# A change to a kernel

A Trainium2 kernel in raw Bass. Each change is traced through the code before it is run; then its result is given, and at the end why.

## The inputs

From the reference program:

~~~python
D_MODEL = 1024
BATCH = 1
SEQ = 256
DEPTH = 2
N_HEADS = 8
QK_NOPE_DIM = 64
QK_ROPE_DIM = 32
V_HEAD_DIM = 64
Q_LORA_RANK = 384
KV_LORA_RANK = 256
ROPE_THETA = 10000.0
Q_BLOCK = 128
CONV_CHANNELS = 512
CONV_WIDTH = 31
POOL_WINDOWS = (2, 4, 8, 16)
POOL_GROUPS = 4
POOL_CHANNELS = 512
POOL_GROUP_DIM = POOL_CHANNELS // POOL_GROUPS
N_BRANCHES = 3
D_FF = -(-8 * D_MODEL // (3 * 256)) * 256
EPS = 1e-6
IN_WIDTHS = (Q_LORA_RANK, KV_LORA_RANK, QK_ROPE_DIM, 2 * CONV_CHANNELS, POOL_CHANNELS, N_BRANCHES * D_MODEL)
D_IN = sum(IN_WIDTHS)
kernel_name = "hybrid_mla_conformer_pool_gated_block"
_drawn_inputs = setup_inputs
def setup_inputs(seed: int = 0) -> dict:
    key = jax.random.key(seed)
    ks = jax.random.split(key, 32)
    L, D = DEPTH, D_MODEL
    def dense(k, shape, fan_in):
        return jax.random.normal(k, shape, jnp.float32) * fan_in ** -0.5
    def gain(k, shape):
        return 1.0 + 0.02 * jax.random.normal(k, shape, jnp.float32)
    x = jax.random.normal(ks[0], (BATCH, SEQ, D), jnp.float32)
    offsets = jax.random.randint(ks[1], (BATCH, 1), 0, 4096, dtype=jnp.int32)
    positions = offsets + jnp.arange(SEQ, dtype=jnp.int32)[None, :]
    return {
        "x": x,
        "positions": positions,
        "mix_norm_pre": gain(ks[2], (L, D)),
        "w_in": dense(ks[3], (L, D, D_IN), D),
        "q_norm": gain(ks[4], (L, Q_LORA_RANK)),
        "w_uq": dense(ks[5], (L, Q_LORA_RANK, N_HEADS * (QK_NOPE_DIM + QK_ROPE_DIM)), Q_LORA_RANK),
        "kv_norm": gain(ks[6], (L, KV_LORA_RANK)),
        "w_uk": dense(ks[7], (L, KV_LORA_RANK, N_HEADS * QK_NOPE_DIM), KV_LORA_RANK),
        "w_uv": dense(ks[8], (L, KV_LORA_RANK, N_HEADS * V_HEAD_DIM), KV_LORA_RANK),
        "w_attn_o": dense(ks[9], (L, N_HEADS * V_HEAD_DIM, D), N_HEADS * V_HEAD_DIM),
        "conv_w": dense(ks[10], (L, CONV_WIDTH, CONV_CHANNELS), CONV_WIDTH),
        "conv_b": 0.02 * jax.random.normal(ks[11], (L, CONV_CHANNELS), jnp.float32),
        "conv_ln_g": gain(ks[12], (L, CONV_CHANNELS)),
        "conv_ln_b": 0.02 * jax.random.normal(ks[13], (L, CONV_CHANNELS), jnp.float32),
        "w_conv_o": dense(ks[14], (L, CONV_CHANNELS, D), CONV_CHANNELS),
        "pool_w": dense(ks[15], (L, POOL_GROUPS, POOL_GROUP_DIM, POOL_GROUP_DIM), POOL_GROUP_DIM),
        "pool_scale": 1.0 + 0.1 * jax.random.normal(ks[16], (L, POOL_CHANNELS), jnp.float32),
        "w_pool_o": dense(ks[17], (L, POOL_CHANNELS, D), POOL_CHANNELS),
        "w_mix_o": dense(ks[18], (L, D, D), D),
        "mix_norm_post": gain(ks[19], (L, D)),
        "ffn_norm_pre": gain(ks[20], (L, D)),
        "w_gate": dense(ks[21], (L, D, D_FF), D),
        "w_up": dense(ks[22], (L, D, D_FF), D),
        "w_down": dense(ks[23], (L, D_FF, D), D_FF),
        "ffn_norm_post": gain(ks[24], (L, D)),
    }
def setup_inputs(seed=0):
    import zlib
    import numpy as np
    out = dict(_drawn_inputs(seed))
    spreads = {}
    factors = {'q_norm': 8.0,
     'kv_norm': 8.0,
     'conv_ln_g': 12.088,
     'conv_ln_b': 21.094,
     'ffn_norm_post': 3.576,
     'pool_scale': 3.719}
    for name, (base, spread) in spreads.items():
        noise = np.random.default_rng([zlib.crc32(name.encode()), seed]).standard_normal(out[name].shape)
        drawn = base * np.exp(spread * noise) if base else spread * noise
        out[name] = __import__('jax').numpy.asarray(drawn.astype(out[name].dtype))
    for name, factor in factors.items():
        out[name] = (out[name] * factor).astype(out[name].dtype)
    return out
~~~

## The kernel

This version passes the check below. Parts that the changes do not touch are left out, as marked.

~~~python
from contextlib import ExitStack
import concourse.bass as bass
import numpy as np
from concourse import mybir
F32 = mybir.dt.float32
F32R = mybir.dt.float32r
I32 = mybir.dt.int32
ALU = mybir.AluOpType
ACT = mybir.ActivationFunctionType
AX_X = mybir.AxisListType.X
P = 128
LAYERS, SEQ, D = 2, 256, 1024
TOK = SEQ // P
KD = D // P
# ... lines 15 to 19 left out
CT = CONV // P
# ... lines 21 to 23 left out
EPS = 1e-6
# ... lines 25 to 41 left out
POOL_LO = {(l, u) for l in range(LAYERS) for u in (U_FFN, U_FFN + 1)}
POOL_LO |= {(l, u) for l in range(1, LAYERS) for u in (0, 1)}
# ... lines 44 to 52 left out
PAIR = (("G", "CQ", "Q", "K", "GATE0", "GATE2", "GATE4", "POOLO", "ATTNO", "CONVO", "MIX",
         "F0", "F1", "F2", "F3", "F4", "FL", "DOWN"),
        ("A", "CKV", "POOL", "V", "GATE1", "GATE3", "GATE5", "POOLO", "ATTNO", "CONVO", "MIX",
         "F0", "F1", "F2", "F3", "F4", "DOWN"))
WIDE = ("MIX", "DOWN")
WARM = 6
LAST_UNIT = (
    {"G": 3, "CQ": 11, "Q": 18, "K": 23, "GATE0": 28, "GATE2": 36, "GATE4": 44, "POOLO": 50, "ATTNO": 54,
     "CONVO": 58, "MIX": 68, "F0": 72, "F1": 80, "F2": 88, "F3": 96, "F4": 104, "FL": 112, "DOWN": 134},
# ... lines 62 to 66 left out
    before = PAIR[pair][:PAIR[pair].index(use)]
# ... lines 68 to 81 left out
R_X, R_CQ, R_CKV, R_MIX, R_F, R_DOWN, NSTAT = 0, 2, 4, 6, 8, 10, 12
STAT_WIDTH = [D, D, Q_RANK, Q_RANK, KV_RANK, KV_RANK, D, D, D, D, D, D]
# ... lines 84 to 92 left out
def turned_at(i):
    hp, at = divmod(i - 5, 4)
    return 2 * hp + at if i >= 5 and hp < HEADS // 2 and at < 2 else None
# ... lines 96 to 106 left out
def build(nc, W, pool_w, par_d, const_d, gain_d, x_d, xc_d, pos_d, out_d):
    with ExitStack() as ctx:
        def sb(name, shape, dt=F32):
            return ctx.enter_context(nc.sbuf_tensor(name, shape, dt))
        def sem(name):
            return ctx.enter_context(nc.semaphore(name))
        raw = sb("raw", [P, RING, WU])
        w_hi = sb("w_hi", [P, RING, WU], F32R)
        w_lo = sb("w_lo", [P, RING, WU], F32R)
        pw_sb = sb("pw_sb", [P, 4 * P])
        x = sb("x_sb", [P, TOK, D])
        xT_hi = sb("xT_hi", [P, KD, SEQ], F32R)
        xT_lo = sb("xT_lo", [P, KD, SEQ], F32R)
        hT_hi = sb("hT_hi", [P, FT, SEQ], F32R)
        hT_lo = sb("hT_lo", [P, FT, SEQ], F32R)
        gain = sb("gain", [P, D])
        const = sb("const", [P, NCONST])
        par = sb("par", [P, LAYERS, NPAR])
        sg = sb("sg", [P, TOK, 512])
        u_hc = sb("u_hc", [P, 2, TOK, 512])
        hcT = sb("hcT", [P, CT, TAPS - 1 + SEQ])
        cacc = sb("cacc", [P, CT, SEQ])
        gates = sb("gates", [P, TOK, 3 * D])
        qk = sb("qk", [P, 2, TOK, HEADS * QK])
        v_sb = sb("v_sb", [P, TOK, HEADS * VDIM])
        diag = sb("diag", [P, SEQ])
        cos2 = sb("cos2", [P, TOK, ROPE])
        sin2 = sb("sin2", [P, TOK, ROPE])
        ang = sb("ang", [P, 6, TOK, HR])
        pos_i = sb("pos_i", [P, TOK], I32)
        pos_f = sb("pos_f", [P, TOK])
        ssq = sb("ssq", [P, LAYERS * NSTAT])
        mean2 = sb("mean2", [P, LAYERS * NSTAT])
        rstd_all = sb("rstd", [P, LAYERS * NSTAT])
        cvar = sb("cvar", [P, TOK])
# ... lines 142 to 152 stand in the diff
        pT = [qk_flat[:, 1536 + 768 * b:1536 + 768 * (b + 1)] for b in range(2)] + [
            buf[:, H_CONV + CT:H_CONV + CT + 3, :].bitcast(F32).rearrange("p k n -> p (k n)") for buf in (hT_hi, hT_lo)]
        junk = qk_flat[:, 0:D]
        pooled = sg[:, :, :].rearrange("p t n -> p (t n)").rearrange("p (g n) -> p g n", g=4)
        u_sb, hc = u_hc[:, 0], u_hc[:, 1]
        q_t = gates[:, :, 2 * D:3 * D].rearrange("p t (h s) -> p t h s", h=HEADS)
        k_t = u_hc[:, :, :, :].rearrange("p b c (t h j) -> p (b c) t h j", t=TOK, h=HEADS)
        turned_q = [gates[:, i // 2, 512 * (i % 2):512 * (i % 2 + 1)] for i in range(QK // BLK)]
        turned_k = [gates[:, 0, D:D + 512], gates[:, 1, D:D + 512], gates[:, 0, D + 512:2 * D]]
        placed_q = [qk_flat[:, 512 * i:512 * (i + 1)] for i in range(QUADS - 1)] + [gates[:, 1, 512:1024]]
        turned_r, placed_r = u_sb[:, 0, :], u_sb[:, 1, :]
        rope_a, rope_b = hc[:, 0, :], hc[:, 1, :]
        xc = hc[:, :, :].rearrange("p t n -> p (t n)").rearrange("p (c n) -> p c n", c=CT)
        sq = sg[:, :, :].rearrange("p t n -> p (t n)").rearrange("p (c n) -> p c n", c=CT)
        hid = u_sb
        x_cols = gates[:, :, 2 * D - KD:3 * D]
# ... lines 169 to 174 stand in the diff
        mask = const[:, K_MASK:K_MASK + SEQ]
        acc = ctx.enter_context(nc.psum_tensor("acc", [P, 4, 512], F32))
        tp = ctx.enter_context(nc.psum_tensor("tp", [P, 2, 512], F32))
        misc = ctx.enter_context(nc.psum_tensor("misc", [P, 2, 512], F32))
        raw_in = [sem(f"raw_in{s}") for s in range(RING)]
        first_in = [sem(f"first_in{h}") for h in range(2)]
        halves_in = [sem(f"halves_in{h}") for h in range(2)]
# ... lines 182 to 206 left out
        half_set = sem("half_set")
        rhalf_done = sem("rhalf_done")
        x_ready = [sem(f"x_ready{t}") for t in range(TOK)]
        ssq_done = sem("ssq_done")
        r_done = sem("r_done")
        mean_done = sem("mean_done")
        gain_in = sem("gain_in")
        pw_in = sem("pw_in")
        yg_done = sem("yg_done")
        half_full = sem("half_full")
        last_silu = sem("last_silu")
        turn_done = sem("turn_done")
        place_in = sem("place_in")
        hid_hi = sem("hid_hi")
# ... lines 221 to 226 stand in the diff
        k_roped = sem("k_roped")
        k_nope = sem("k_nope")
        r_turned = sem("r_turned")
        r_out = sem("r_out")
        r_in = sem("r_in")
        r_hi = sem("r_hi")
# ... lines 233 to 260 left out
        stored = sem("stored")
        between_p = [nc.dram_tensor(f"between_p{n}", (QUADS, P, 6 * BLK), F32, kind="Internal").ap() for n in range(2)]
        between_r = nc.dram_tensor("between_r", (QUADS, P, TOK * KV_RANK // QUADS), F32, kind="Internal").ap()
        block = ctx.enter_context(nc.Block())
        def tokens(t):
            return slice(t * P, (t + 1) * P)
        def shared(n):
            return qk_flat[:, 0:2 * P] if n % 2 == 0 else qk_flat[:, 2 * P:6 * P]
        def probs(n, i):
# ... lines 270 to 275 stand in the diff
            return ap.bitcast(F32)
        def lo_ready(eng, g):
            eng.wait_ge(pool_lo if on_pool(g) else lo_done, lo_count(g))
        def acc_full(eng, l, b, use):
            pair, t = b // 2, b % 2
            if use in WIDE:
                pair, t = 0, b // 2
            if t == 0:
                eng.wait_ge(full[pair], l * FULL[pair] + fulls(pair, use))
            else:
                eng.wait_ge(unit_used, l * UNITS + LAST_UNIT[pair][use] + 1)
        def acc_freed(eng, l, b, use):
            eng.wait_ge(free[b], l * FREED[b // 2] + freed(b // 2, use) + 1)
        def tp_filled(eng, l, n):
            eng.wait_ge(tp_full[n % 2], l * TP_FULL + n // 2 + 1 - TP_GIVEN)
        def tp_emptied(eng, l, n):
            eng.wait_ge(tp_free[n % 2], l * (T_USES // 2) + n // 2 + 1)
        def hid_tiles(j):
            return slice(4 * j, min(4 * j + 4, FT))
# ... lines 295 to 299 left out
        def move_keys(eng, l, part):
            for h in range(2):
                eng.wait_ge(misc_full[h], l * 2 + 1)
            for i in range(HEAD_MOVES // 2 * part, HEAD_MOVES // 2 * (part + 1)):
                c, q = divmod(i, QUADS)
                eng.wait_ge(k_turned, l * (QK // BLK) + c + 1)
                eng.dma_start(u_hc[BLK * c:BLK * (c + 1), q // 2, q % 2, :], turned_k[c][BLK * q:BLK * (q + 1), :]
# ... lines 307 to 313 left out
        def hi_stored(eng, l, n):
            given = l == 0 and TP[n] in FIRST_ORDER
            eng.wait_ge(tp_hi, l * len(HI_OF) + (FIRST_ORDER if given else HI_OF).index(TP[n]) + 1)
        def misc_emptied(eng, l, b, use):
            eng.wait_ge(misc_free[b], l * M_USES + use + 1)
        def stat_ready(eng, l, n):
            eng.wait_ge(r_done, l * NSTAT + n + 1)
# ... lines 321 to 323 left out
        def rstd(l, n):
            return rstd_all[:, l * NSTAT + n:l * NSTAT + n + 1]
        @block.sync
        def _(sp):
            def load_columns(t, piece):
                edges = (0 if t == 0 else KD, KD + 2 * P, KD + 4 * P, KD + D)
                c = slice(edges[piece], edges[piece + 1])
                sp.dma_start(x_cols[:, t, c], xc_d[t * P:(t + 1) * P, c]).then_inc(xc_in[t][piece], 16)
# ... lines 332 to 334 left out
            def load(l, u, width):
                g = l * UNITS + u
                if RING <= g < RING + WHOLE:
                    sp.wait_ge(unit_used, g - RING + 1)
                elif g >= RING:
                    lo_ready(sp, g - RING)
                if g == HALVED:
                    for h in range(2):
                        c = slice(512 * h, 512 * (h + 1))
                        sp.dma_start(raw[:, g, c], W[g * P:(g + 1) * P, c]).then_inc(halves_in[h], 16)
                    return
                sp.dma_start(raw[:, g % RING, 0:width], W[g * P:(g + 1) * P, 0:width]
                             ).then_inc(raw_in[g % RING], 16)
            def load_gain(l, n):
                if l or n:
                    sp.wait_ge(yg_done, l * 8 + n * 4)
                sp.dma_start(gain[:, :], gain_d[l * 2 + n:l * 2 + n + 1, :].to_broadcast((P, D))
                             ).then_inc(gain_in, 16)
            def load_pool_weights(l):
                if l:
                    tp_filled(sp, l - 1, TPN["MT1"])
                sp.dma_start(pw_sb[:, :], pool_w[l * P:(l + 1) * P, :]).then_inc(pw_in, 16)
            def place(l, j, q):
                sp.wait_ge(turn_done, TOK * (l * CHUNKS + j + 1))
                if l or j:
                    sp.wait_ge(hid_lo, TOK * (l * CHUNKS + j))
                width = (hid_tiles(j).stop - 4 * j) * BLK
                for c in range(QUADS):
                    src, dst = (gates[BLK * at:BLK * (at + 1), i, D // QUADS * to:D // QUADS * (to + 1)]
                                .rearrange("p (t n) -> p t n", t=TOK)[:, :, 0:width]
                                for i, at, to in ((0, q, c), (1, c, q)))
                    sp.dma_start(dst, src).then_inc(place_in, 16)
            def blocks_out(between, turned, ready, count, out):
                sp.wait_ge(ready, count)
                sp.dma_start(between.rearrange("q p m -> p q m"),
                             turned.rearrange("p (q m) -> p q m", q=QUADS)).then_inc(out, 16)
            def blocks_in(between, placed, out, count, landed):
                sp.wait_ge(out, 16 * count)
                for q in range(QUADS):
                    sp.dma_start(placed[BLK * q:BLK * (q + 1), :].rearrange("f (a m) -> f a m", a=QUADS),
                                 between[q].rearrange("(a f) m -> f a m", a=QUADS)).then_inc(landed, 16)
            for l in range(LAYERS):
                for u in range(0 if l else 1, UNITS):
# ... lines 378 to 385 left out
                    if l == 0 and u == U_G + 4:
                        for t in range(TOK):
                            sp.dma_start(x[:, t, :], x_d[t * P:(t + 1) * P, :]).then_inc(x_in[t], 16)
                    if u == U_POOL:
                        load_pool_weights(l)
                    if u == U_GATE + 5:
                        move_keys(sp, l, 1)
# ... lines 393 to 396 left out
                    for hp, after in enumerate(P_OUT):
                        if u == after:
                            if 2 * l + hp // 2:
                                sp.wait_ge(p_in[hp % 2], 16 * QUADS * (2 * l + hp // 2))
                            blocks_out(between_p[hp % 2], turned_p, p_turned, l * STEPS + 2 * hp + 2, p_out)
                        if u == after + 1:
                            blocks_in(between_p[hp % 2], pT[hp], p_out, l * HEADS // 2 + hp + 1, p_in[hp % 2])
                    if u == U_CQ:
# ... lines 405 to 416 stand in the diff
                pe.matmul(out, a_hi, b_hi, start=start, stop=False)
                pe.matmul(out, a_hi, b_lo, start=False, stop=False)
                return pe.matmul(out, a_lo, b_hi, start=False, stop=stop)
            XT, HT = (xT_hi, xT_lo), (hT_hi, hT_lo)
            def tok_mm(g, t, kts, width, banks, srcT, first, last):
                s_hi, s_lo = srcT
                s = g % RING
# ... lines 424 to 432 left out
            for l in range(LAYERS):
# ... lines 434 to 436 left out
                def bank_free(b, use):
                    pair = b // 2
                    i = PAIR[pair].index(use)
                    last = PAIR[pair][i - 1] if i else "DOWN" if l else None
                    if last in WIDE:
                        pe.wait_ge(x_ready[b // 2], (l if i else l - 1) * 4 + 2 * WIDE.index(last) + b % 2 + 1)
# ... lines 443 to 450 left out
                def col_group(u0, n, per, width, pair, use, srcT, kt0=0, beside=None, after=None, mid=None, begun=0):
                    for i in range(begun, n):
# ... lines 453 to 455 left out
                        for t in range(TOK):
# ... lines 457 to 462 left out
                            mm = tok_mm(base + u0 + i, t, kts, width, [acc[:, b, 0:width]], srcT,
# ... lines 464 to 476 left out
                def x_transposes(l, name, t):
                    for h in range(2):
                        pe.wait_ge(x_ready[t], l * 4 + (h + 1 if name == "F" else h - 1))
# ... lines 480 to 487 left out
                def first_group(u0, name, use, then):
                    hi0 = l * len(HI_OF) + HI_OF.index(f"{name}0") + 1
                    def products(i, t, src, w, last=False):
                        s, b = (base + u0 + i) % RING, acc[:, 2 * (i // 4) + t, :]
# ... lines 492 to 525 left out
                def given_group():
                    def whole(i, t, j):
                        kt = 2 * i + j
                        return pe.matmul(acc[:, t, :], x_cols[:, t, KD + kt * P:KD + (kt + 1) * P],
# ... lines 530 to 542 left out
                    def products(i, t, src, w, last=False, tiles=(0, 1)):
                        for j in tiles:
                            kt = 2 * i + j
                            mm = pe.matmul(acc[:, t, :], src[:, kt, tokens(t)], w[:, i, 512 * j:512 * (j + 1)],
# ... lines 547 to 574 left out
                def last_halves(u0, n, tail):
                    for h in range(2):
                        for i in range(n - tail, n):
                            s = (base + u0 + i) % RING
                            c = slice(512 * h, 512 * (h + 1))
                            mm = mm3(acc[:, 2 + h, :], hT_hi[:, i, tokens(1)], hT_lo[:, i, tokens(1)],
# ... lines 581 to 583 left out
                        if h == 0:
                            mm.then_inc(half_full, 1)
                def wide_group(u0, n, use, srcT, waits, ahead=None):
                    def one(i, t, second):
# ... lines 588 to 590 left out
                        mm = tok_mm(base + u0 + i, t, [i], 512, [acc[:, 2 * t, :], acc[:, 2 * t + 1, :]],
# ... lines 592 to 596 left out
                    for first, last in [(0, 2)] + [(i, i + 1) for i in range(2, n - 5)] + [(n - 5, n)]:
                        order = (1, 0) if use == "DOWN" and first == 0 else (0, 1)
                        for t in order:
                            if t == 1 and last == n and use == "DOWN" and l + 1 == LAYERS:
# ... lines 601 to 630 left out
                for i in range(3):
                    unit_ready(U_Q + i)
                    for t in range(TOK):
# ... lines 634 to 637 left out
                        mm = tok_mm(base + U_Q + i, t, [i], 384, [acc[:, t, 0:384], misc[:, t, 0:384]], HT, 0, 2)
# ... lines 639 to 688 left out
                def weighted_values(half):
                    b = TPN[f"V{half}"] % 2
                    tp_wait(TPN[f"V{half}"])
                    for hp in (2 * half, 2 * half + 1):
                        pe.wait_ge(p_in[hp % 2], 16 * QUADS * (2 * l + half + 1))
# ... lines 694 to 772 left out
                wide_group(U_DOWN, FT, "DOWN", HT, down_waits,
                           (lambda: x_transposes(l + 1, "X", 0)) if l + 1 < LAYERS else None)
        @block.scalar
        def _(act):
# ... lines 777 to 780 left out
            for l in range(LAYERS):
# ... lines 782 to 795 left out
                def bank(b, use):
                    acc_full(act, l, b, use)
                def stat(n):
                    stat_ready(act, l, n)
                    return rstd(l, n)
                def square(n, src, scale=1.0, at=None):
                    i = (l if at is None else at) * NSTAT + n
                    if i:
                        act.wait_ge(ssq_done, i)
                    act.activation(junk[:, 0:src.shape[-1]], src, ACT.Square, scale=scale,
                                   accum_out=ssq[:, i:i + 1]).then_inc(ssq_done, 1)
                def hi_scaled(name, dst):
# ... lines 808 to 811 left out
                    act.activation(dst, split3(src, dst.shape[1]), ACT.Copy).then_inc(tp_hi, 1)
                def hi_T(name, dst, by=1.0):
# ... lines 814 to 816 left out
                    act.activation(dst, split3(tp[0:dst.shape[0], n % 2, 0:w], dst.shape[1]), ACT.Copy, scale=by
                                   ).then_inc(tp_hi, 1)
                def wide_square(at, n, t, use):
                    acc_full(act, at, 2 * t, use)
                    square(n, acc[:, 2 * t:2 * t + 2, :].rearrange("p a n -> p (a n)"), at=at)
                def x_square(n, t, count):
                    act.wait_ge(x_ready[t], count)
                    square(n, x[:, t, :])
                def entry(u0, name, n, post, at, r_post, count):
                    wide_square(at, r_post, 0, post)
# ... lines 827 to 830 left out
                    wide_square(at, r_post + 1, 1, post)
# ... lines 832 to 836 left out
                if l == 0:
# ... lines 838 to 842 left out
                    for h in range(2):
                        c = slice(512 * h, 512 * (h + 1))
                        act.wait_ge(halves_in[h], 16)
                        act.activation(w_hi[:, HALVED, c], raw[:, HALVED, c], ACT.Copy
# ... lines 847 to 851 left out
                else:
                    entry(U_G, "X", R_X, "DOWN", l - 1, R_DOWN, l * 4)
                his(5, 6)
                bank(0, "G")
                act.activation(sg[:, 0, :], acc[:, 0, :], ACT.Sigmoid, scale=stat(R_X)).then_inc(free[0], 1)
                his(6, 8)
                bank(1, "G")
                act.activation(sg[:, 1, :], acc[:, 1, :], ACT.Sigmoid, scale=stat(R_X + 1)).then_inc(free[1], 1)
# ... lines 860 to 863 left out
                for t in range(TOK):
                    n = TPN["HC0"] + t
                    tp_filled(act, l, n)
                    act.activation(hcT[:, :, TAPS - 1 + t * P:TAPS - 1 + (t + 1) * P],
                                   split3(tp[:, n % 2, :], CT), ACT.Copy).then_inc(tp_free[n % 2], 1)
                his(12, 16)
                for t in range(TOK):
                    bank(t, "CQ")
                    act.activation(cq[:, t, 0:Q_RANK], acc[:, t, 0:Q_RANK], ACT.Copy,
                                   scale=rstd(l, R_X + t)).then_inc(free[t], 1)
# ... lines 874 to 882 left out
                for t in range(TOK):
                    bank(2 + t, "CKV")
                    act.activation(cq[:, t, Q_RANK:Q_RANK + CKV_W], acc[:, 2 + t, 0:CKV_W], ACT.Copy,
                                   scale=rstd(l, R_X + t)).then_inc(free[2 + t], 1)
# ... lines 887 to 890 left out
                if l == 0:
                    act.wait_ge(ang_ready, 1)
                    act.activation(sin2[:, :, 0:HR], ang[:, 4], ACT.Sin, scale=-1.0)
# ... lines 894 to 898 left out
                act.wait_ge(ssq_done, l * NSTAT + R_MIX)
                for half_ in range(2):
                    for t in range(TOK):
                        bank(t, "Q")
                        src, done = ((acc, free), (misc, misc_free))[half_]
                        act.activation(q_sb[:, t, 384 * half_:384 * (half_ + 1)], src[:, t, 0:384], ACT.Copy,
                                       scale=stat(R_CQ + t)).then_inc(done[t], 1)
                act.wait_ge(r_in, 16 * QUADS * (l + 1))
                for t in range(TOK):
                    act.activation(r_part(hT_hi, t), r_placed(t), ACT.Copy).then_inc(r_hi, 1)
                his(23, 26)
                act.wait_ge(r_lo, TOK * (l + 1))
                for t in range(TOK):
                    bank(2 + t, "POOL")
                    act.activation(u_sb[:, t, :], acc[:, 2 + t, :], ACT.Copy,
                                   scale=rstd(l, R_X + t)).then_inc(free[2 + t], 1)
                def store_q(q):
                    act.wait_ge(q_in, 16 * HEAD_MOVES * (l + 1))
                    src = placed_q[q][0:QK, :].rearrange("p (t h j) -> p t h j", t=TOK, h=HEADS)
                    act.activation(q_t[0:QK, :, :, q * BLK:(q + 1) * BLK], src, ACT.Copy).then_inc(q_stored, 1)
                his(26, 27)
                for t in range(TOK):
                    bank(t, "K")
                    act.activation(k_sb[:, t, :].rearrange("p (h d) -> p h d", h=HEADS)[:, :, 0:NOPE],
                                   acc[:, t, :].rearrange("p (h d) -> p h d", h=HEADS), ACT.Copy,
                                   scale=stat(R_CKV + t)).then_inc(k_nope, 1)
                    act.wait_ge(k_nope, l * TOK + (t + 1))
                    act.sem_inc(free[t], 1)
                for h in range(2):
                    act.wait_ge(misc_full[h], l * 2 + 1)
                    act.activation(pooled[:, 2 * h:2 * h + 2, :], split3(misc[:, h, :], 2),
                                   ACT.Copy).then_inc(misc_free[h], 1)
                his(27, 28)
                for t in range(TOK):
                    bank(2 + t, "V")
                    act.activation(v_sb[:, t, :], acc[:, 2 + t, :], ACT.Copy,
                                   scale=rstd(l, R_CKV + t)).then_inc(free[2 + t], 1)
                his(28, 29)
                def conv_square():
                    act.wait_ge(centred, l + 1)
                    act.activation(sq[:, :, :], xc, ACT.Square).then_inc(sq_done, 1)
                def conv_silu():
                    act.wait_ge(scaled_done, l + 1)
                    for c in range(CT):
                        act.activation(sq[:, c, :], xc[:, c, :], ACT.Silu, scale=par[:, l, C_LG + c:C_LG + c + 1],
                                       bias=par[:, l, C_LB + c:C_LB + c + 1]).then_inc(csilu, 1)
                    act.wait_ge(csilu, l * CT + CT)
                    act.activation(hT_hi[:, H_CONV:H_CONV + CT, :], sq[:, :, :], ACT.Copy).then_inc(conv_hi, 1)
                def share_out(n):
                    act.wait_ge(inv_done, l * STEPS + (n + 1))
                    for i in range(2):
                        p = probs(n, i)
                        e = act.activation(p, p, ACT.Copy, scale=rinv[:, n % 2, i:i + 1])
                    e.then_inc(shared_out, 1)
                def exponentials(n):
# ... lines 954 to 957 left out
                    for i in range(2):
                        e = act.activation(probs(n, i), split3(misc[:, n % 2, i * keys:(i + 1) * keys], n % 2 + 1),
                                           ACT.Exp, scale=-1.0, bias=nmx[:, n % 2, i:i + 1],
                                           accum_out=rsum[:, n % 2, i:i + 1])
                    e.then_inc(exp_done, 1)
                for i in range(GATES):
# ... lines 964 to 967 left out
                    if i % 4 == 3:
                        pair, branch, h = j % 2, j // 2, j % 2
                        for t in range(TOK):
                            bank(2 * pair + t, f"GATE{j}")
                            act.activation(gates[:, t, branch * D + 512 * h:branch * D + 512 * (h + 1)],
                                           acc[:, 2 * pair + t, :], ACT.Tanh,
                                           scale=rhalf[:, l * TOK + t:l * TOK + t + 1]
# ... lines 975 to 1001 left out
                def hi_hidden(j):
                    act.wait_ge(place_in, 16 * QUADS * QUADS * (l * CHUNKS + j + 1))
                    for t in range(TOK):
                        act.activation(hid_part(hT_hi, j, t), placed_for(j, t), ACT.Copy).then_inc(hid_hi, 1)
                his(74, 77)
                for t in range(TOK):
                    bank(t, "F0")
                    act.activation(sg[:, t, :], acc[:, t, :], ACT.Silu, scale=stat(R_F + t)
                                   ).then_inc(free[t], 1)
                his(77, 81)
                for j in range(1, FULL_CHUNKS):
                    his(U_FFN + 8 * j + 4, U_FFN + 8 * j + 8)
                    for t in range(TOK):
                        bank(t, f"F{j}")
                        acc_freed(act, l, 2 + t, f"F{j - 1}")
                        act.activation(sg[:, t, :], acc[:, t, :], ACT.Silu, scale=rstd(l, R_F + t)
# ... lines 1018 to 1022 left out
                for t in range(TOK):
                    bank(t, "FL")
                    acc_freed(act, l, 2 + t, "F4")
                    act.activation(sg[:, t, 0:LAST_W], acc[:, t, 0:LAST_W], ACT.Silu, scale=rstd(l, R_F + t)
# ... lines 1027 to 1029 left out
                hi_hidden(4)
                his(121, 128)
                hi_hidden(5)
                his(128, 135)
            wide_square(LAYERS - 1, R_DOWN, 0, "DOWN")
            i = LAYERS * NSTAT - 1
            act.wait_ge(half_full, 1)
# ... lines 1037 to 1046 stand in the diff
            dve.memset(hcT[:, :, 0:TAPS - 1], 0.0).then_inc(pad_zero, 1)
            def post_norm(l, t, which):
                n = (R_MIX, R_DOWN)[which] + t
# ... lines 1050 to 1059 stand in the diff
                stat_ready(dve, l, n)
                for h in range(2):
                    k = slice(512 * h, 512 * (h + 1))
# ... lines 1063 to 1068 stand in the diff
                    g = base + u
                    if on_pool(g):
                        return
                    s, width = g % RING, unit_width(u)
                    dve.wait_ge(hi_done, hi_count(g))
                    for first, end, col in unit_scales(u) or []:
                        ins = dve.scalar_tensor_tensor(
                            out=w_lo[:, s, first:end], in0=raw[:, s, first:end], scalar=par[:, l, col:col + 1],
                            in1=f(w_hi[:, s, first:end]), op0=ALU.mult, op1=ALU.subtract)
# ... lines 1078 to 1084 left out
                def scaled(name, tiles, width, col):
# ... lines 1086 to 1090 left out
                    dve.tensor_tensor(v, v, g, ALU.mult).then_inc(mul_done, 1)
# ... lines 1092 to 1097 left out
                def x_parts(name, t, col, between=None):
# ... lines 1099 to 1102 left out
                    for h in range(2):
                        k = slice(4 * h, 4 * h + 4)
                        lo_T(f"{name}{2 * t + h}", xT_lo[:, k, tokens(t)], xT_hi[:, k, tokens(t)])
                def bank(b, use):
                    acc_full(dve, l, b, use)
                done = [l * 3 * 2]
                def rope(dst, src):
# ... lines 1110 to 1115 left out
                    dve.tensor_tensor(a, src, c, ALU.mult).then_inc(rope_step, 1)
                    dve.tensor_tensor(b[:, :, :, 0:HR], src[:, :, :, HR:ROPE], s0, ALU.mult).then_inc(rope_step, 1)
                    dve.tensor_tensor(b[:, :, :, HR:ROPE], src[:, :, :, 0:HR], s1, ALU.mult).then_inc(rope_step, 1)
# ... lines 1119 to 1122 left out
                    return dve.tensor_tensor(dst, a, b, ALU.add)
                tapped = [0]
                def taps(count):
                    for c, k in TAP_ORDER[tapped[0]:tapped[0] + count]:
# ... lines 1127 to 1129 left out
                        if k == 0:
                            ins = dve.tensor_scalar(cacc[:, c, :], src, w, par[:, l, C_CB + c:C_CB + c + 1],
                                                    ALU.mult, ALU.add)
                        else:
                            dve.wait_ge(conv_dve, i - CT + 1)
                            ins = dve.scalar_tensor_tensor(out=cacc[:, c, :], in0=src, scalar=w, in1=cacc[:, c, :],
                                                           op0=ALU.mult, op1=ALU.add)
                        ins.then_inc(conv_dve, 1)
                        tapped[0] += 1
                if l:
                    post_norm(l - 1, 0, 1)
                    x_parts("X", 0, C_PRE)
                    los(0, 4)
                    post_norm(l - 1, 1, 1)
                    los(4, 5)
                    x_parts("X", 1, C_PRE)
                else:
                    def parts(h, t):
                        k = slice(4 * h, 4 * h + 4)
                        lo_T(f"X{2 * t + h}", xT_lo[:, k, tokens(t)], xT_hi[:, k, tokens(t)])
                    def scaled_given(t, first, last):
# ... lines 1151 to 1153 left out
                        return dve.tensor_tensor(v, v, g, ALU.mult)
# ... lines 1155 to 1169 left out
                    for h in range(2):
                        c = slice(512 * h, 512 * (h + 1))
# ... lines 1172 to 1176 left out
                for t in range(TOK):
                    bank(2 + t, "A")
                    acc_freed(dve, l, t, "G")
                    stat_ready(dve, l, R_X + t)
                    dve.scalar_tensor_tensor(out=hc[:, t, :], in0=acc[:, 2 + t, :], scalar=rstd(l, R_X + t),
                                             in1=sg[:, t, :], op0=ALU.mult, op1=ALU.mult).then_inc(free[2 + t], 1)
# ... lines 1183 to 1247 left out
                def conv_centre():
                    dve.wait_ge(misc_full[0], l * 2 + 2)
                    dve.tensor_tensor(xc, cacc[:, :, :], misc[:, 0:1, 0:SEQ].to_broadcast((P, CT, SEQ)),
# ... lines 1251 to 1253 left out
                def conv_var():
                    dve.wait_ge(misc_full[1], l * 2 + 2)
                    dve.tensor_scalar(cvar[:, :], misc[:, 1, 0:TOK], EPS, None, ALU.add).then_inc(var_in, 1)
                def conv_diag():
                    dve.wait_ge(cstd, l + 1)
                    for t in range(TOK):
                        dve.tensor_scalar(diag[:, tokens(t)], ident, crstd[:, t:t + 1], float(CONV),
                                          ALU.mult, ALU.mult).then_inc(diag_done, 1)
                def conv_scale():
                    dve.wait_ge(spread, l + 1)
                    dve.tensor_tensor(xc, xc, misc[:, 1:2, 0:SEQ].to_broadcast((P, CT, SEQ)),
                                      ALU.mult).then_inc(misc_free[1], 1)
# ... lines 1266 to 1271 left out
                def maxima(n):
# ... lines 1273 to 1276 left out
                    for i in range(2):
                        own = misc[:, n % 2, i * keys:(i + 1) * keys]
                        ins = dve.tensor_tensor_reduce(own, own, mask[:, SEQ - keys:SEQ], -1.0, LARGEST,
                                                       ALU.add, ALU.min, nmx[:, n % 2, i:i + 1])
# ... lines 1281 to 1289 left out
                for i in range(GATES):
# ... lines 1291 to 1295 left out
                    if i == MT_AFTER:
                        for h in range(2):
                            k = slice(H_POOL + 2 * h, H_POOL + 2 * h + 2)
# ... lines 1299 to 1301 left out
                def tile_sum(src, which):
                    dve.tensor_tensor(cprod[:, :, :], src[:, 0:2, :], src[:, 2:4, :], ALU.add).then_inc(csum_done, 1)
                    dve.wait_ge(csum_done, l * 4 + 2 * which + 1)
                    dve.tensor_tensor(csum[:, which, :], cprod[:, 0, :], cprod[:, 1, :], ALU.add
                                      ).then_inc(csum_done, 1)
                dve.wait_ge(conv_dve, (l + 1) * len(TAP_ORDER))
                tile_sum(cacc, 0)
                def gate(branch, h, t, use):
                    b = 2 * h + t
                    bank(b, use)
                    g = gates[:, t, branch * D + 512 * h:branch * D + 512 * (h + 1)]
                    return dve.scalar_tensor_tensor(out=g, in0=g, scalar=1.0, in1=acc[:, b, :],
                                                    op0=ALU.add, op1=ALU.mult)
# ... lines 1315 to 1317 left out
                def merge(h):
                    for t in range(TOK):
                        acc_freed(dve, l, 2 * h + t, "CONVO")
                        dve.wait_ge(summed, l * 4 + (2 * h + t + 1))
                        g = gates[:, t, D + 512 * h:D + 512 * (h + 1)]
                        dve.tensor_tensor(gates[:, t, 512 * h:512 * (h + 1)], g,
                                          gates[:, t, 2 * D + 512 * h:2 * D + 512 * (h + 1)],
                                          ALU.add).then_inc(merged, 1)
                los(53, 55)
                for h in range(2):
                    k = slice(H_O + 2 * h, H_O + 2 * h + 2)
# ... lines 1329 to 1348 left out
                def lo_m(n):
                    h, t = n // 2, n % 2
                    k = slice(4 * h, 4 * h + 4)
                    name = f"M{n}"
                    hi_stored(dve, l, TPN[name])
                    dve.scalar_tensor_tensor(out=xT_lo[:, k, tokens(t)], in0=split3(tp[:, TPN[name] % 2, :], 4),
                                             scalar=0.5, in1=f(xT_hi[:, k, tokens(t)]), op0=ALU.mult,
# ... lines 1356 to 1365 left out
                post_norm(l, 0, 0)
                x_parts("F", 0, C_PREF)
                los(69, 73)
                post_norm(l, 1, 0)
# ... lines 1370 to 1386 left out
                def hidden(t, use):
# ... lines 1388 to 1391 left out
                    stat_ready(dve, l, R_F + t)
                    dve.scalar_tensor_tensor(out=hid[:, t, :], in0=acc[:, 2 + t, :],
                                             scalar=rstd(l, R_F + t), in1=sg[:, t, :],
                                             op0=ALU.mult, op1=ALU.mult).then_inc(free[2 + t], 1)
# ... lines 1396 to 1408 left out
                for t in range(TOK):
                    bank(t, "FL")
                    dve.wait_ge(last_silu, l * TOK + t + 1)
                    dve.scalar_tensor_tensor(out=hid[:, t, 0:LAST_W], in0=acc[:, t, LAST_W:2 * LAST_W],
                                             scalar=rstd(l, R_F + t), in1=sg[:, t, 0:LAST_W],
                                             op0=ALU.mult, op1=ALU.mult).then_inc(free[t], 1)
                los(117, 121)
                turn(5, 0)
                lo_hidden(4)
# ... lines 1418 to 1430 stand in the diff
                ins.then_inc(setup, 1)
                pool.wait_ge(setup, linked[0])
            def angles():
                link(pool.tensor_copy(pos_f[:, :], pos_i[:, :]))
                freq = const[:, K_FREQ:K_FREQ + HR]
                for t in range(TOK):
                    link(pool.tensor_scalar(ang[:, 0, t, :], freq, pos_f[:, t:t + 1], None, ALU.mult))
                for which, shift in ((4, 0.0), (5, 0.25)):
                    turns, back, part = ang[:, 1], ang[:, 2], ang[:, 3]
                    link(pool.tensor_scalar(turns, ang[:, 0], 1.0 / TWO_PI, shift, ALU.mult, ALU.add))
                    link(pool.tensor_scalar(turns, turns, ROUND, None, ALU.add))
                    link(pool.tensor_scalar(turns, turns, ROUND, None, ALU.subtract))
                    src = ang[:, 0]
                    for c in TURN:
                        link(pool.tensor_scalar(part, turns, c, None, ALU.mult))
                        link(pool.tensor_tensor(back, src, part, ALU.subtract))
                        src = back
                    link(pool.tensor_scalar(back, back, shift * TWO_PI, PI_BELOW, ALU.add, ALU.min))
                    link(pool.tensor_scalar(ang[:, which], back, -PI_BELOW, None, ALU.max))
                pool.sem_inc(ang_ready, 1)
            for l in range(LAYERS):
                base = l * UNITS
                def norm(n, at=None):
                    i = (l if at is None else at) * NSTAT + n
                    pool.wait_ge(ssq_done, i + 1)
                    by = float(QK) if n in (R_CQ, R_CQ + 1) else 1.0
                    pool.tensor_scalar(mean2[:, i:i + 1], ssq[:, i:i + 1], by / STAT_WIDTH[n], by * EPS,
                                       ALU.mult, ALU.add).then_inc(mean_done, 1)
                    pool.wait_ge(mean_done, i + 1)
                    pool.tensor_tensor(rstd_all[:, i:i + 1], mean2[:, i:i + 1], half[:, :], ALU.pow
                                       ).then_inc(r_done, 1)
# ... lines 1462 to 1476 left out
                else:
                    norm(R_DOWN, l - 1)
                    lo(0)
                    lo(1)
                    norm(R_DOWN + 1, l - 1)
                    norm(R_X)
                    norm(R_X + 1)
                for t in range(TOK):
                    i = l * NSTAT + R_X + t
                    stat_ready(pool, l, R_X + t)
                    pool.tensor_scalar(rhalf[:, l * TOK + t:l * TOK + t + 1], rstd_all[:, i:i + 1], 0.5, 0.0,
                                       ALU.mult, ALU.add).then_inc(rhalf_done, 1)
# ... lines 1489 to 1502 left out
                for n in range(STEPS):
                    pool.wait_ge(exp_done, l * STEPS + (n + 1))
                    pool.tensor_tensor(rinv[:, n % 2, :], rsum[:, n % 2, :], minus[:, :].to_broadcast((P, 2)),
                                       ALU.pow).then_inc(inv_done, 1)
                pool.wait_ge(var_in, l + 1)
                pool.tensor_tensor(crstd[:, :], cvar[:, :], half[:, :].to_broadcast((P, TOK)), ALU.pow
                                   ).then_inc(cstd, 1)
                for h in range(2):
                    for t in range(TOK):
                        acc_freed(pool, l, 2 * h + t, "ATTNO")
                        s = gates[:, t, 2 * D + 512 * h:2 * D + 512 * (h + 1)]
                        pool.tensor_tensor(s, s, gates[:, t, 512 * h:512 * (h + 1)], ALU.add
                                           ).then_inc(summed, 1)
                norm(R_MIX)
                lo(U_FFN)
                lo(U_FFN + 1)
                norm(R_MIX + 1)
                norm(R_F)
                norm(R_F + 1)
# ... lines 1522 to 1533 stand in the diff
    if U_CKV <= u < U_Q:
        return 2 * CKV_W
    if U_Q <= u < U_POOL:
        return HEADS * QK
    return WU
def weight_stream(a):
    out = np.zeros((LAYERS, UNITS, P, WU), np.float32)
# ... lines 1541 to 1545 left out
    edges = np.cumsum([0, Q_RANK, KV_RANK + ROPE, CONV, CONV, 512, 3 * D])
# ... lines 1547 to 1557 left out
    for g in range(2):
        n = slice(512 * g, 512 * (g + 1))
# ... lines 1560 to 1568 left out
    return out.reshape(LAYERS * UNITS * P, WU)
def parameters(a):
    cols = [a[name].reshape(LAYERS, -1, P).transpose(2, 0, 1)
            for name in ("mix_norm_pre", "ffn_norm_pre", "q_norm", "kv_norm", "pool_scale",
                         "conv_b", "conv_ln_g", "conv_ln_b")]
    cw = a["conv_w"].reshape(LAYERS, TAPS, CT, P).transpose(3, 0, 2, 1).reshape(P, LAYERS, CT * TAPS)
    return np.ascontiguousarray(np.concatenate(cols + [cw], axis=2))
def x_columns(a):
    c = a["x"].reshape(TOK, P, KD, P).transpose(0, 3, 2, 1).reshape(TOK, P, D)
    g = a["mix_norm_pre"][0].reshape(KD, P).T
    return np.ascontiguousarray(np.concatenate([np.stack([g, g]), c], axis=2).reshape(TOK * P, KD + D))
# ... lines 1580 to 1592 left out
def kernel(**inputs):
# ... lines 1594 to 1596 left out
    arrays = {
        "weights": weight_stream(a),
        "pool_weights": np.ascontiguousarray(a["pool_w"].transpose(0, 2, 1, 3).reshape(LAYERS * P, 4 * P)),
        "params": parameters(a),
        "consts": constants(),
        "gains": np.ascontiguousarray(np.stack([a["mix_norm_post"], a["ffn_norm_post"]], 1).reshape(2 * LAYERS, D)),
        "x_rows": np.ascontiguousarray(a["x"].reshape(SEQ, D)),
# ... lines 1604 to 1609 left out
    out = nc.dram_tensor("out_rows", (SEQ, D), F32, kind="ExternalOutput").ap()
    build(nc, *args, out)
    r = run_bass_kernel_spmd(nc, [arrays], core_ids=[0])
    return r.results[0]["out_rows"].reshape(1, SEQ, D)
~~~

## The check

Each version is built for the chip and then run in the instruction-level simulator with its race detector on. The run must end, and the outputs must be finite and agree with the reference within bounds. A version can fail by a data race, a semaphore race, a deadlock, NaN or inf, wrong values, a read of memory that it has not written, or a refusal by the build. The simulator fills memory that was never written with NaN and refuses most reads of bytes that still belong to an earlier tile.

## Change 1, to the kernel above

~~~diff
--- before.py
+++ after.py
@@ -142,11 +142,12 @@
         crstd = sb("crstd", [P, TOK])
         half = sb("half", [P, 1])
         minus = sb("minus", [P, 1])
+        root = sb("root", [P, 1])
         rhalf = sb("rhalf", [P, LAYERS * TOK])
         nmx = sb("nmx", [P, 2, 2])
         rsum = sb("rsum", [P, 2, 2])
         rinv = sb("rinv", [P, 2, 2])
-        end_sq = sb("end_sq", [P, 2])
+        end_sq = sb("end_sq", [P, 3])
         q_sb, k_sb = qk[:, 0], qk[:, 1]
         qk_flat = qk[:, :, :, :].rearrange("p a t n -> p (a t n)")
         turned_p = qk_flat[:, 768:1536]
@@ -169,6 +170,7 @@
         turned, placed = (gates[:, i, 0:D].rearrange("p (q t k j) -> p q t k j", q=QUADS, t=TOK, k=4)
                           for i in range(2))
         cq = gates[:, :, D:D + Q_RANK + CKV_W]
+        end_y = cacc[:, :, :].rearrange("p c n -> p (c n)")
         csum, cprod = (u_sb[:, i, :].rearrange("p (a n) -> p a n", a=2) for i in range(2))
         ident = const[:, K_ID:K_ID + P]
         ones = const[:, K_ONE:K_ONE + P]
@@ -221,6 +223,7 @@
         hid_lo = sem("hid_lo")
         half_sq = sem("half_sq")
         half_mean = sem("half_mean")
+        root_in = sem("root_in")
         pad_zero = sem("pad_zero")
         rope_step = sem("rope_step")
         q_roped = sem("q_roped")
@@ -270,6 +273,10 @@
             return shared(n).rearrange("p (k i n) -> p i k n", i=2, n=P)[:, i]
         def p_blocks(buf):
             return buf.rearrange("p (q a i j) -> p q a i j", q=QUADS, a=3, i=2)
+        def last_part(eng, n):
+            eng.wait_ge(x_ready[1], 4 * (LAYERS - 1) + 2 + n + 1)
+            k = slice(D // 4 * n, D // 4 * (n + 1))
+            eng.dma_start(out_d[P:2 * P, k], x[:, 1, k]).then_inc(stored, 16)
         def split3(ap, a):
             return ap.rearrange("p (a b) -> p a b", a=a)
         def f(ap):
@@ -405,12 +412,13 @@
                         load_gain(l, 0)
                     if u == U_FFN + 12:
                         load_gain(l, 1)
-            for t in range(TOK):
-                for h in range(2):
-                    sp.wait_ge(x_ready[t], 4 * (LAYERS - 1) + 3 + h)
-                    k = slice(512 * h, 512 * (h + 1))
-                    sp.dma_start(out_d[t * P:(t + 1) * P, k], x[:, t, k]).then_inc(stored, 16)
-            sp.wait_ge(stored, 16 * 2 * TOK)
+            for h in range(2):
+                sp.wait_ge(x_ready[0], 4 * (LAYERS - 1) + 3 + h)
+                k = slice(512 * h, 512 * (h + 1))
+                sp.dma_start(out_d[0:P, k], x[:, 0, k]).then_inc(stored, 16)
+            for n in range(0, 4, 2):
+                last_part(sp, n)
+            sp.wait_ge(stored, 16 * 6)
         @block.tensor
         def _(pe):
             def mm3(out, a_hi, a_lo, b_hi, b_lo, start, stop):
@@ -1037,10 +1045,15 @@
             act.wait_ge(ssq_done, i)
             act.activation(junk[:, 0:512], acc[:, 2, :], ACT.Square, scale=D ** -0.5,
                            accum_out=end_sq[:, 0:1]).then_inc(half_sq, 1)
-            act.wait_ge(half_sq, 1)
+            act.wait_ge(root_in, 1)
+            act.wait_ge(yg_done, 8 * LAYERS - 1)
+            act.activation(acc[:, 2, 511:512], end_sq[:, 2:3], ACT.Copy).then_inc(root_in, 1)
+            act.wait_ge(root_in, 2)
             acc_full(act, LAYERS - 1, 2, "DOWN")
-            act.activation(junk[:, 0:512], acc[:, 3, :], ACT.Square, scale=D ** -0.5,
-                           accum_out=ssq[:, i:i + 1]).then_inc(ssq_done, 1)
+            act.activation(junk[:, 0:513], acc[:, 2:4, :].rearrange("p a n -> p (a n)")[:, 511:1024], ACT.Square,
+                           scale=D ** -0.5, accum_out=ssq[:, i:i + 1]).then_inc(ssq_done, 1)
+            for n in range(1, 4, 2):
+                last_part(act, n)
         @block.vector
         def _(dve):
             dve.memset(diag[:, :], 0.0).then_inc(zeros_set, 1)
@@ -1050,10 +1063,7 @@
                 at = l * 8 + which * 4 + 2 * t
                 dve.wait_ge(gain_in, 16 * (2 * l + which + 1))
                 for h in range(2):
-                    if at == 8 * LAYERS - 2 and h == 0:
-                        dve.wait_ge(half_sq, 1)
-                    else:
-                        dve.wait_ge(ssq_done, l * NSTAT + n + 1)
+                    dve.wait_ge(ssq_done, l * NSTAT + n + 1)
                     k = slice(512 * h, 512 * (h + 1))
                     dve.tensor_tensor(acc[:, 2 * t + h, :], acc[:, 2 * t + h, :], gain[:, k], ALU.mult
                                       ).then_inc(yg_done, 1)
@@ -1063,6 +1073,19 @@
                     dve.wait_ge(yg_done, at + h + 1)
                     dve.scalar_tensor_tensor(out=x[:, t, k], in0=acc[:, 2 * t + h, :], scalar=rstd(l, n),
                                              in1=x[:, t, k], op0=ALU.mult, op1=ALU.add).then_inc(x_ready[t], 1)
+            def last_norm():
+                at = 8 * LAYERS - 2
+                dve.wait_ge(gain_in, 16 * 2 * LAYERS)
+                dve.wait_ge(half_sq, 1)
+                dve.tensor_tensor(end_y[:, 0:512], acc[:, 2, :], gain[:, 0:512], ALU.mult).then_inc(yg_done, 1)
+                dve.wait_ge(ssq_done, LAYERS * NSTAT)
+                dve.tensor_tensor(end_y[:, 512:D], acc[:, 3, :], gain[:, 512:D], ALU.mult).then_inc(yg_done, 1)
+                stat_ready(dve, LAYERS - 1, R_DOWN + 1)
+                for j in range(4):
+                    k = slice(D // 4 * j, D // 4 * (j + 1))
+                    dve.wait_ge(yg_done, at + j // 2 + 1)
+                    dve.scalar_tensor_tensor(out=x[:, 1, k], in0=end_y[:, k], scalar=rstd(LAYERS - 1, R_DOWN + 1),
+                                             in1=x[:, 1, k], op0=ALU.mult, op1=ALU.add).then_inc(x_ready[1], 1)
             for l in range(LAYERS):
                 base = l * UNITS
                 def lo(u):
@@ -1418,13 +1441,14 @@
                 los(121, 128)
                 lo_hidden(5)
                 los(128, 135)
-            for t in range(TOK):
-                post_norm(LAYERS - 1, t, 1)
+            post_norm(LAYERS - 1, 0, 1)
+            last_norm()
         @block.gpsimd
         def _(pool):
             pool.memset(half[:, :], -0.5).then_inc(half_set, 1)
             pool.memset(minus[:, :], -1.0).then_inc(half_set, 1)
-            pool.wait_ge(half_set, 2)
+            pool.memset(root[:, :], 0.5).then_inc(half_set, 1)
+            pool.wait_ge(half_set, 3)
             linked = [0]
             def link(ins):
                 linked[0] += 1
@@ -1522,12 +1546,12 @@
             norm(R_DOWN, LAYERS - 1)
             i = LAYERS * NSTAT - 1
             pool.wait_ge(half_sq, 1)
-            pool.tensor_scalar(end_sq[:, 1:2], end_sq[:, 0:1], 1.0, EPS, ALU.mult, ALU.add).then_inc(half_mean, 1)
+            pool.tensor_scalar(end_sq[:, 1:2], end_sq[:, 0:1], float(D), D * EPS, ALU.mult, ALU.add
+                               ).then_inc(half_mean, 1)
             pool.wait_ge(half_mean, 1)
+            pool.tensor_tensor(end_sq[:, 2:3], end_sq[:, 1:2], root[:, :], ALU.pow).then_inc(root_in, 1)
             pool.wait_ge(ssq_done, i + 1)
-            pool.tensor_tensor(mean2[:, i:i + 1], ssq[:, i:i + 1], end_sq[:, 1:2], ALU.add).then_inc(mean_done, 1)
-            pool.wait_ge(mean_done, i + 1)
-            pool.tensor_tensor(rstd_all[:, i:i + 1], mean2[:, i:i + 1], half[:, :], ALU.pow).then_inc(r_done, 1)
+            pool.tensor_tensor(rstd_all[:, i:i + 1], ssq[:, i:i + 1], half[:, :], ALU.pow).then_inc(r_done, 1)
 def unit_width(u):
     if U_CQ <= u < U_CKV:
         return 2 * Q_RANK
~~~

### Trace

1. Hunks in order.
 - Buffers: `root` [P,1] is added, and `end_sq` grows from 2 to 3 columns.
 - `end_y` is a flat alias of `cacc`.
 - Semaphore `root_in` is added.
 - `last_part(eng, n)` waits on `x_ready[1]` and stores one quarter of `x[:, 1]` into `out_d[P:2*P]`, incrementing `stored`.
 - SP tail: two half stores for token tile 0, quarters 0 and 2 for tile 1, and a wait for 96 on `stored`.
 - ACT tail: waits on `root_in` and `yg_done`, a one-column Copy into `acc[:, 2, 511:512]`, a 513-column Square over banks 2 and 3, then quarters 1 and 3 stored.
 - `post_norm` loses its special case; `last_norm` is added and replaces `post_norm(LAYERS - 1, 1, 1)`.
 - Pool start: third memset, with `half_set` waited to 3. Pool tail: scaled sum, a pow by `root`, and a direct pow of `ssq`, without `mean_done`.

2. New storage. `root` and the extra column add 8 bytes per partition before any padding. `RING` and `NCONST` are left out, so the total cannot be formed. One semaphore more is asked of the 256 on the core, of which some are reserved. `cacc` is [P, CT, SEQ] with CT = 512/128 = 4, so `end_y` has 4·256 = 1024 = D columns. The slices 0:512, 512:D and the quarters of 256 fit.

3. Arithmetic. The first Square uses scale D^-0.5, so `end_sq[:, 0]` = S0/D, where S0 is the first half's sum of squares. Pool then forms `end_sq[:, 1]` = S0 + D·EPS, and `end_sq[:, 2]` is its square root, since `root` holds 0.5. The Copy puts that root in column 511. The second Square covers columns 511..1023, which is 513 values: (S0 + D·EPS)/D + S1/D = mean + EPS. Pool raises `ssq` to -0.5. Is EPS lost or counted twice? It enters once, at `D * EPS`, and the later `ADD` is gone. Right to fp32 rounding; the argument of the root is positive.

4. Does the overwritten column 511 lose data that is still needed? DVE reads `acc[:, 2, :]` in `last_norm`'s first product. ACT waits `yg_done` for 8·2 - 1 = 15. `yg_done` is at 12 before the last DOWN norm, `post_norm(1, 0, 1)` has `at` = 8 + 4 + 0 = 12 and makes 13 and 14, and the first `last_norm` product makes 15. So the Copy starts after that product has finished. Afterwards DVE reads only `end_y` and bank 3. The first ACT Square of bank 2 also precedes, because `root_in` 1 follows Pool's wait on `half_sq`.

5. Bank conflicts. PE finishes bank 2 before `half_full` (h == 0 of `last_halves`, `acc[:, 2 + h, :]`), and may still write bank 3 while ACT writes bank 2; those are different banks, which the PSUM page of the Trainium skill measures as clean. DVE's first product on bank 2 waits `half_sq`, after ACT's Square. ACT's second Square touches both banks, and waits `acc_full(act, LAYERS - 1, 2, "DOWN")`, where t = 1 and the wait is on the last unit. DVE reads `acc[:, 3, :]` only after `ssq_done` = 24, which that Square raises on completion. No overlapping pair remains between engines.

6. ACT against itself. `junk[:, 0:513]` overwrites what the first half Square wrote. The removed `act.wait_ge(half_sq, 1)` ordered these two; now `root_in` ≥ 1 does, through Pool's `half_sq` wait, then `half_mean`, then the pow. The earlier 1024-column `junk` write is covered by `act.wait_ge(ssq_done, i)` with i = 23. The written column 511 is read by ACT only after `act.wait_ge(root_in, 2)`, which the Copy itself raises. Closed by that line.

7. `root_in` has two incrementers. Could ACT's own increment meet the wait for 1? ACT issues its increment only after that wait passes, so 1 is always Pool's and 2 always ACT's. No ambiguity.

8. Pool tail. Reads of `end_sq[:, 1:2]` follow `half_mean` 1; `root` follows `half_set` 3; `ssq[:, i:i + 1]` follows `ssq_done` 24. `rstd_all` column 23 then raises `r_done` to 24, matching `stat_ready(dve, 1, 11)`: 12 + 11 + 1 = 24. The dropped `mean_done` increment is the last one, and column 23 of `mean2` is read by nothing printed. The operands are all [P,1] in SBUF, legal for Pool; pow is used there already. Any other wait on `half_set` is in left-out lines; a third increment cannot starve it.

9. Cycle check. ACT waits for DVE's `yg_done` 15. DVE needs `post_norm(1, 0, 1)`: `ssq_done` 23 (from `wide_square` on tile 0, already issued on ACT) and `r_done` 23 (Pool's `norm(R_DOWN, LAYERS - 1)`), then `gain_in` 64 and `half_sq` 1 (ACT, issued earlier). Pool needs `half_sq` and gives `root_in`. Only then does DVE block on `ssq_done` 24, which ACT can now give. PE's last halves are asked for nothing new. No circle closes.

10. `last_norm` reads. `end_y[:, k]` for j = 0..3 waits `yg_done` 15, 15, 16, 16, given by the products that wrote those halves. The `cacc` bytes were last used in layer 1's convolution: `tile_sum` and `conv_centre` on DVE, with `centred` handed to ACT and results returned long before the FFN. Does another engine read `cacc` late? No printed line on PE, ACT or Pool names it; some conv lines are left out. The STT takes two SBUF inputs starting at partition 0. The product takes a single PSUM input.

11. `x_ready[1]`. Before the tail it stands at 4 + 2 = 6. The four quarters give 7, 8, 9, 10. `last_part` waits 4·1 + 2 + n + 1 = 7 + n, so n = 0 → 7, n = 1 → 8, n = 2 → 9, n = 3 → 10. Each store reads only its finished quarter, while later quarters write other columns. Tile 0 keeps 7 and 8 from `post_norm`. The old special case at `at` = 14 is never reached by `post_norm` now.

12. `stored`. SP issues 2 + 2 DMAs and ACT 2: six, each 16, total 96 = `16 * 6`. Several DMAs share the semaphore, but its one wait asks for the full total, so the early-count hazard in the DMA page does not apply. DMAs from ACT are HWDGE, the same kind as SP. The output regions are disjoint: rows 0..127 in halves, rows 128..255 in quarters.

13. PSUM write form. The Copy writes one fp32 column at byte 2044 of bank 2: a 4-byte element, aligned, and legal for ScalarE. The 513-column read crosses from bank 2 to bank 3; the passing kernel's `wide_square` reads both banks at once through the same flattening, and the advanced page says trn2 reads several banks in one instruction.

14. Weighing. No fault was found on any schedule. The riskiest access is ACT's write of `acc[:, 2, 511:512]` into a bank DVE has just read; `act.wait_ge(yg_done, 8 * LAYERS - 1)` closes it with the exact count 15. Left-out uses of `cacc` and `half_set` hold the remaining doubt. The forecast is that the version passes.

Verdict before the run: it passes the check (chance of passing: 88 in 100).

### Result

The version passed the check. It also gave the right result on a Trainium2 chip.

## Why change 1 passed

A near version was refused by the build:

~~~text
ValueError: I-8516 (InstTensorTensor): outs[0], tensor 'acc', is in PSUM, which the Pool engine (nc.gpsimd) cannot read or write, and the compiler refuses it. Issue this instruction on nc.vector or nc.scalar, or give it a tensor in SBUF
  line 1633, in kernel: build(nc, *args, out)
  line 1443, in build: @block.gpsimd
  line 1550, in _: pool.tensor_tensor(acc[:, 2, 511:512], end_sq[:, 1:2], root[:, :], ALU.pow).then_inc(root_in, 1)
~~~

From that version to this one:

~~~diff
--- before.py
+++ after.py
@@ -148,5 +148,5 @@
         rsum = sb("rsum", [P, 2, 2])
         rinv = sb("rinv", [P, 2, 2])
-        end_sq = sb("end_sq", [P, 2])
+        end_sq = sb("end_sq", [P, 3])
         q_sb, k_sb = qk[:, 0], qk[:, 1]
         qk_flat = qk[:, :, :, :].rearrange("p a t n -> p (a t n)")
@@ -1047,4 +1047,7 @@
                            accum_out=end_sq[:, 0:1]).then_inc(half_sq, 1)
             act.wait_ge(root_in, 1)
+            act.wait_ge(yg_done, 8 * LAYERS - 1)
+            act.activation(acc[:, 2, 511:512], end_sq[:, 2:3], ACT.Copy).then_inc(root_in, 1)
+            act.wait_ge(root_in, 2)
             acc_full(act, LAYERS - 1, 2, "DOWN")
             act.activation(junk[:, 0:513], acc[:, 2:4, :].rearrange("p a n -> p (a n)")[:, 511:1024], ACT.Square,
@@ -1074,7 +1077,7 @@
                 at = 8 * LAYERS - 2
                 dve.wait_ge(gain_in, 16 * 2 * LAYERS)
-                dve.wait_ge(half_full, 1)
+                dve.wait_ge(half_sq, 1)
                 dve.tensor_tensor(end_y[:, 0:512], acc[:, 2, :], gain[:, 0:512], ALU.mult).then_inc(yg_done, 1)
-                acc_full(dve, LAYERS - 1, 2, "DOWN")
+                dve.wait_ge(ssq_done, LAYERS * NSTAT)
                 dve.tensor_tensor(end_y[:, 512:D], acc[:, 3, :], gain[:, 512:D], ALU.mult).then_inc(yg_done, 1)
                 stat_ready(dve, LAYERS - 1, R_DOWN + 1)
@@ -1547,6 +1550,5 @@
                                ).then_inc(half_mean, 1)
             pool.wait_ge(half_mean, 1)
-            pool.wait_ge(yg_done, 8 * LAYERS - 1)
-            pool.tensor_tensor(acc[:, 2, 511:512], end_sq[:, 1:2], root[:, :], ALU.pow).then_inc(root_in, 1)
+            pool.tensor_tensor(end_sq[:, 2:3], end_sq[:, 1:2], root[:, :], ALU.pow).then_inc(root_in, 1)
             pool.wait_ge(ssq_done, i + 1)
             pool.tensor_tensor(rstd_all[:, i:i + 1], ssq[:, i:i + 1], half[:, :], ALU.pow).then_inc(r_done, 1)
~~~

The version folds EPS and the first half's sum into the second Square by overwriting column 511 of PSUM bank 2. That write is the fragile point: it must come from an engine that can reach PSUM, and only after the vector engine has read the column.

Both hold. Pool leaves the root in SBUF: `pool.tensor_tensor(end_sq[:, 2:3], end_sq[:, 1:2], root[:, :], ALU.pow)`. ScalarE, which may write 4-byte values to PSUM, then runs `act.activation(acc[:, 2, 511:512], end_sq[:, 2:3], ACT.Copy)`. Before it stands `act.wait_ge(yg_done, 8 * LAYERS - 1)`: the count 15 is reached only by `last_norm`'s first product, the last reader of bank 2's old contents. `act.wait_ge(root_in, 2)` then orders the 513-column Square after the Copy.

The near version had Pool write `acc[:, 2, 511:512]` itself. The build refused that instruction by name: `outs[0], tensor 'acc', is in PSUM`. The third column of `end_sq` and the ACT Copy exist to route around it. The deciding rule is in the message and in the Trainium skill's PSUM page, which agree that GpSimd cannot access PSUM. The kernel before the change wrote only SBUF in Pool's tail (`mean2`, `rstd_all`, `end_sq`), so the rule never came up. The near version's timing was not run.

The trace in hindsight. The forecast was right. Steps 4 and 13 decide it: the overwrite waits for 8·2 - 1 = 15, after counts 12, 13 and 14, and the Copy is a single fp32 column at byte 511·4 = 2044, written by an engine allowed in PSUM. Step 8 checked that every Pool operand in the tail lies in SBUF, which is exactly the rule the near version broke. Step 3's sum is right: 513 columns give mean + EPS once. The pass settles step 10's doubt about left-out uses of `cacc` and step 8's about other waits on `half_set`, which rested on lines not printed, and step 2's unformed space total.

To carry over. When a value computed on GpSimd must end up in PSUM, check that GpSimd writes it to SBUF and that an engine that can reach PSUM carries it over, after a wait that counts the last reader of the overwritten column's bank.
